# A change to a kernel

A Trainium2 kernel in raw Bass. Each change is traced through the code before it is run; then its result is given, and at the end why.

## The inputs

From the reference program:

~~~python
D_MODEL = 1024
BATCH = 1
SEQ = 256
DEPTH = 1
HEAD_DIM = 64
N_HEADS_MOBA = 8
N_HEADS_SB = 8
W_MOBA = N_HEADS_MOBA * HEAD_DIM
W_SB = N_HEADS_SB * HEAD_DIM
MOBA_BLOCK = 256
MOBA_TOPK = 3
Q_CHUNK = 128
PEER_HEADS = 8
PEER_NKEYS = 128
PEER_N_EXPERTS = PEER_NKEYS * PEER_NKEYS
PEER_QDIM = 256
PEER_HALF = PEER_QDIM // 2
PEER_TOPK = 16
PEER_TOK_CHUNK = 128
RMS_EPS = 1e-6
IN_SPLITS = [W_MOBA, W_MOBA, W_MOBA, W_SB, W_SB, W_SB, D_MODEL, D_MODEL]
IN_WIDTH = sum(IN_SPLITS)
DEPTH_2 = 2
GRID_W = 64
CTX_LEN = 256
N_MIXERS = 3
FFN_HIDDEN = -(-8 * D_MODEL // (3 * 256)) * 256
CONV_WIDTH = 3
MLA_HEADS = D_MODEL // 64
MLA_Q_LORA = 3 * D_MODEL // 4
MLA_KV_LORA = D_MODEL // 4
MLA_NOPE = 64
MLA_ROPE = 32
MLA_V = 64
DIFF_HEADS = 8
DIFF_HEAD_DIM = D_MODEL // (2 * DIFF_HEADS)
ROPE_THETA = 10000.0
NORM_EPS = 1e-6
Q_BLOCK = 128
_drawn_inputs = setup_inputs
def setup_inputs(seed=0):
    out = dict(first_inputs(seed))
    for name, value in second_inputs(seed + 1).items():
        if name != "x":
            out[name + "_2"] = value
    return out
def setup_inputs(seed=0):
    import zlib
    import numpy as np
    out = dict(_drawn_inputs(seed))
    spreads = {}
    factors = {'norm1_g': 3.566,
     'norm2_g': 2.682,
     'final_norm_g': 4.859,
     'ctx_2': 4.269,
     'norm_mix_g_2': 4.061,
     'norm_ffn_g_2': 19.633,
     'conv_b_2': 32.649,
     'mla_q_norm_g_2': 31.418,
     'mla_kv_norm_g_2': 42.054,
     'mla_qn_nope_g_2': 41.968,
     'mla_qn_rope_g_2': 64.0,
     'mla_kn_nope_g_2': 51.268,
     'mla_kn_rope_g_2': 52.587}
    for name, (base, spread) in spreads.items():
        noise = np.random.default_rng([zlib.crc32(name.encode()), seed]).standard_normal(out[name].shape)
        drawn = base * np.exp(spread * noise) if base else spread * noise
        out[name] = jnp.asarray(drawn.astype(out[name].dtype))
    for name, factor in factors.items():
        out[name] = (out[name] * factor).astype(out[name].dtype)
    return out
~~~

## The kernel

This version passes the check below. Parts that the changes do not touch are left out, as marked.

~~~python
from contextlib import ExitStack
import numpy as np
import concourse.bass as bass
from concourse import mybir
P = 128
T = 256
D = 1024
KD = D // P
HID = 2816
KH = HID // P
HEADS = 8
DH = 64
PH, KEYS, TOPK = 8, 128, 16
MH, NOPE, ROPE, MV = 16, 64, 32, 64
# ... lines 15 to 28 left out
AX = mybir.AxisListType
def firsts(table):
    out, at = {}, 0
    for name, n in table:
        out[name] = at
        at += n
    return out
HALVES = 2 * HEADS
MODS = 24
FIRST = 6
# ... lines 39 to 54 stand in the diff
EARLY = [("qkv", 0)]
for _s in range(1, FIRST):
    EARLY += [("qkv", _s)] + mod_turns(_s - 1)
for _s in range(HALVES + 3):
    for _j in beat_mods(_s)[:1]:
        EARLY += mod_turns(_j)
    if _s in BEAT:
        EARLY.append(chunk_name(BEAT[_s]))
    for _j in beat_mods(_s)[1:]:
        EARLY += mod_turns(_j)
    if _s >= 4 and _s % 2 == 0:
        EARLY.append(("pair", (_s - 4) // 2))
    if 2 <= _s < HALVES + 2:
# ... lines 68 to 71 left out
MLAG = 2
MATT = []
for _s in range(MH + MLAG + 1):
    if 0 <= _s - MLAG < MH:
        MATT += [("turn", 2 * (_s - MLAG)), ("turn", 2 * (_s - MLAG) + 1)]
    if _s >= MLAG + 2 and _s % 2 == 0:
        MATT.append(("pair", (_s - MLAG - 2) // 2))
# ... lines 79 to 90 left out
def layer0(s, first):
    ups = [(f"up_{s}", 22, 22)] if s == "lat" else [("up_ctx", 24, UP_FIRST), ("turn_p", 0, 2), ("up_rest", 0, 22 - UP_FIRST)]
    outs = [("conv_out_ctx", 4, 4)] if s == "ctx" else [("conv_outs", 0, len(CONV_OUTS)), ("conv_out_lat", 4, 0)]
    return first + outs + [(f"ffnnorm_{s}", 0, 1)] + ups + [(f"down_{s}", 11, 4)]
SECOND = 8
PEER = [("peer_q", 0), ("turn_x2", 0), ("turn_x2", 1), ("peer_scores", 0), ("peer_q", 1), ("peer_scores", SECOND)]
PEER += [("peer_q", _s) for _s in range(2, 6)] + [("peer_scores", 1), ("peer_scores", 2)]
PEER += [("peer_q", 6), ("peer_q", 7)] + [("peer_scores", _g) for _g in range(3, 8)]
# ... lines 99 to 105 stand in the diff
STREAMS = ["norm1", "norm2", "ffnnorm_lat", "mixnorm1_lat", "ffnnorm1"]
STAGES = ([("turn_x", 0, 4), ("norm1", 0, 1), ("vectors", 0, 2), ("early", 0, len(EARLY)), ("qkv", 12, 0),
           ("gates", 8, 0), ("outs", 0, len(OUTS)), ("out_moba", 2, 0), ("out_sb", 2, 0), ("mixes", 0, len(MIXES)), ("mix", 4, 0),
           ("norm2", 0, 1), ("turn_keys", 0, 4), ("mod_turn", 0, 1),
           ("peer", 0, len(PEER)), ("peer_q", RING_Q, 0)]
# ... lines 111 to 120 left out
PLACE |= {x: GROUP["mixes"] + n for n, x in enumerate(MIXES)} | {x: GROUP["conv_outs"] + n for n, x in enumerate(CONV_OUTS)}
# ... lines 122 to 125 left out
RUNS = [("qkv", 20), ("mix", 4), ("peer_q", 2), ("conv_in_lat", 12), ("up_lat", 33), ("up_1", 33)]
LOGGED = ["mixnorm1_ctx", "ffnnorm_lat", "mixnorm1_lat", "ffnnorm1"]
NORM_RUNS = ["qkv", "peer_q", "conv_in_lat", "up_lat", "up_1"]
RUN_OF = {"qkv": ("qkv", 0), "gates": ("qkv", 12), "mix": ("mix", 0), "peer_q": ("peer_q", 0), "conv_in_lat": ("conv_in_lat", 0), "up_lat": ("up_lat", 0), "down_lat": ("up_lat", 22),
# ... lines 130 to 132 left out
for _run, _n in RUNS:
    SPLIT_BEFORE[_run] = list(_count)
# ... lines 135 to 137 left out
GROUPS_P = SLOTS_P // TOPK
# ... lines 139 to 143 left out
def rows_by(by, n):
    return sum(1 for m in range(n) if by(m))
def by_tensor(n):
    return not by_vector(n)
CTX_AT = ([("scores", 2, 0), ("query", 6, 2), ("query", 7, 4), ("scores", 3, 4)]
          + [("scores", _g, 6) for _g in range(4, 8)]
          + [("conv_in", _s, 8 + 4 * _s) for _s in range(12)] + [("convolve", _g, 52 + 3 * _g) for _g in range(4)]
# ... lines 151 to 156 left out
UP_COLS = [D, D, HID - 2 * D]
def deep_out(kind, s):
    if kind == "conv_in":
        return 4 * (s // 4), D
    if kind == "conv_out":
        return 0, D
# ... lines 163 to 190 left out
    axis, half = ROPE // 2, ROPE // 4
# ... lines 192 to 216 left out
def program(nc, w, consts_dram, out_dram):
    with ExitStack() as ctx:
        def sb(name, shape, dt=F32):
            return ctx.enter_context(nc.sbuf_tensor(name, shape, dt))
        def sem(name):
            return ctx.enter_context(nc.semaphore(name))
        bank = [ctx.enter_context(nc.psum_tensor(f"bank{b}", [P, 512], F32)) for b in range(BANKS)]
        wide = [ctx.enter_context(nc.psum_tensor(f"wide{b}", [P, 1024], F32)) for b in range(2)]
        sbank = [wide[b // 2][:, 512 * (b % 2):512 * (b % 2) + 512] for b in range(4)]
# ... lines 226 to 231 left out
        cvec = sb("cvec", [P, KD, 32])
# ... lines 233 to 236 left out
        h_ctx = sb("h_ctx", [P, KD, T])
# ... lines 238 to 248 left out
        top_scratch = sb("top_scratch", [P, 288])
        rows_m = sb("rows_m", [P, D])
        big = sb("big", [P, 10368])
        big_at = nc.sbuf_base - 4 * 10368
        more = sb("more", [P, 18432])
        more_at = nc.sbuf_base - 4 * 18432
        def over(name, shape, at):
            return nc.alloc_sbuf_tensor_at(name, shape, F32R, offset=at)
        def view(a, at, *dims, dt=None):
            n = int(np.prod(dims))
            if dt is BF16:
                v = a[:, at:at + n // 2].bitcast(BF16)
            elif dt is not None:
                v = a[:, at:at + n].bitcast(dt)
            else:
                v = a[:, at:at + n]
            names = "abcd"[:len(dims)]
            return v.rearrange(f"p ({' '.join(names)}) -> p {' '.join(names)}",
                               **{x: d for x, d in zip(names, dims)})
# ... lines 268 to 271 left out
        logit = view(more, 12288, 3, PACK)
        prob = view(more, 14848, 3, PACK)
        expo = view(more, 16384, 3, PACK)
        soft = [rstd[:, c, 0:PACK] for c in range(2)] + [view(more, 17920, PACK)]
# ... lines 276 to 278 left out
        x_tok = view(more, 9472, 2, D)
        ctx_tok = view(big, 0, 2, D)
        masks = view(more, 13824, 2 * PACK)
        vrows = view(more, 13568, P)
        brows = view(more, 13696, P)
        pq = view(big, 0, 16, T)
        keys_t = view(big, 4096, 16, P)
        keys = view(more, 14848, 16, P)
        x2_tok = view(big, 8320, 2, D)
        score = view(more, 14336, 2, 16, P)
        top = view(top_scratch, 0, 2, TOPK)
        top_i = view(top_scratch, 32, 2, TOPK, dt=U32)
        top_f = view(top_scratch, 64, 2, TOPK)
        best = view(top_scratch, 96, TOPK)
# ... lines 293 to 299 stand in the diff
        eq = std[:, 1, 256:512].rearrange("p (k m) -> p k m", k=TOPK)
        diags = ([rstd[:, 1, P * j:P * j + P] for j in range(4)] + [rstd[:, 0, T + P * j:T + P * j + P] for j in range(2)]
                 + [std[:, 0, T + P * j:T + P * j + P] for j in range(2)])
        ubuf = [view(more, D * j, D) for j in (12, 13, 2, 3, 4, 5)]
        vbuf = [view(more, D * j, D) for j in (6, 7, 0, 1, 8, 9, 10, 11)]
# ... lines 305 to 310 stand in the diff
        onesg = rows_m[:, :].rearrange("p (k n) -> p k n", k=KD)
        cproj = view(big, 0, 24, T)
        z = view(big, 6144, KD, T + 2)
        hid = view(big, 0, KH, T)
        w_hi = [over(f"high_weights{b}", [P, SLOT], more_at + 4 * SLOT * ((b - CHUNK["conv_in_lat"]) % SLOTS))
                for b in range(SLOTS)]
# ... lines 317 to 328 left out
        kcat = view(more, 0, MH, 2 * T)
        vmla = view(more, 8192, 4, MH * MV)
        o_mla = view(more, 12288, KD, T)
        mprob = [view(more, 14336, 2, 2 * T), view(more, 15360, 2, 2 * T), view(big, 7296, 2, 2 * T)]
        mprob_t = [view(more, 16384, 4, T), view(more, 17408, 4, T), view(big, 8320, 4, T)]
        kvlat_sq = view(more, 12288, 2, 2 * T)
        kpe_sq = view(more, 13312, 2 * T)
        qlat_sq = view(more, 13824, 6, T)
        key_sq = view(more, 15360, 2, 2 * T)
        nope_sq, rope_sq = view(more, 12288, 2, 2 * T), view(sq.rearrange("p k t -> p (k t)"), 0, 2, T)
        roped = view(sq.rearrange("p k t -> p (k t)"), 512, 2, T)
        turned = view(sq.rearrange("p k t -> p (k t)"), 1024, 2, T)
        side = [sbank[2], sbank[3]]
        h_tok = view(big, 8320, 2, D)
# ... lines 343 to 387 left out
        s_soft_exp = sem("softmax_exp_done")
        s_arg = sem("stick_argument_ready")
        s_mod_used = sem("modulation_weights_used")
        s_mod_left = sem("modulation_rows_copied")
        m_landed = [sem(f"modulation_weights_landed{j}") for j in range(3)]
# ... lines 393 to 399 stand in the diff
        s_gated = sem("gates_ready")
        s_mixed = sem("mixed_ready")
        s_mix_hi = sem("high_mixed_ready")
        s_mix_lo = sem("split_mixed_ready")
        s_shift = sem("peer_shifted_ready")
# ... lines 405 to 428 left out
        s_cvec = sem("conditioning_ready")
# ... lines 430 to 451 left out
        def steps(eng, first, count, size=4):
            runs = count // size
            if runs >= 2:
                with eng.Fori(0, runs) as i:
                    for s in range(size):
                        yield i * size + (first + s), first + s, i
            else:
                runs = 0
            for s in range(runs * size, count):
                yield first + s, first + s, 0
# ... lines 462 to 479 left out
        def wait_side_full(eng, x):
            eng.wait_ge(side_full[side_bank(x)], SIDE.index(x) // 2 + 1)
        def wait_side_free(eng, x):
            eng.wait_ge(side_free[side_bank(x)], SIDE.index(x) // 2 + 1)
        def wait_emptied(eng, stage, s, i=0):
            g = group(stage, s)
            eng.wait_ge(free[g % BANKS], i + (g // BANKS + 2))
# ... lines 487 to 498 left out
        def at(a, n, lo, size):
# ... lines 500 to 508 left out
        def _(sp):
# ... lines 510 to 515 left out
            def load_wide(stage, m, n, kt=KD, cols=WIDE, first=0):
                mv = m.rearrange("(k p) n -> p k n", p=P)
                for j, s, i in steps(sp, 0, n):
                    load(stage, s, i, mv[:, :, bass.ds(j * cols + first, cols)], (kt, cols))
            def load_deep(stage, m, n):
                mv = m.rearrange("(k p) n -> p k n", p=P)
# ... lines 522 to 525 left out
            def load_columns(stage, first, m, lo, cols):
                mv = m.rearrange("(k p) n -> p k n", p=P)
# ... lines 528 to 544 left out
            def load_layer0(s, first):
                mv = w["conv_w_in_2"][0].rearrange("(k p) n -> p k n", p=P)
                for c in range(2):
                    load(first, c, 0, mv[:, :, c * WIDE:(c + 1) * WIDE], (KD, WIDE))
                sp.wait_ge(v_landed[(SLOTS_P - 1) % VBUFS], 16 * ((SLOTS_P - 1) // VBUFS + 1))
                for j, c, i in steps(sp, 2, 10):
                    load(first, c, i, mv[:, :, bass.ds(j * WIDE, WIDE)], (KD, WIDE))
                load_wide(f"conv_out_{s}", w["conv_w_out_2"][0], 4)
                load_ffn(f"up_{s}", f"down_{s}", 0)
            for b in range(SLOTS):
                sp.sem_inc(w_free[b], 1)
# ... lines 556 to 566 left out
            load_wide("gates", w["w_in"][0], 8, first=12 * WIDE)
            for stage, key in (("out_moba", "w_out_moba"), ("out_sb", "w_out_sb")):
                mv = w[key][0].rearrange("(k p) n -> p k n", p=P)
                for s in range(2):
                    load(stage, s, 0, mv[:, :, s * 512:(s + 1) * 512], (4, 512))
            wait_emptied(sp, "pair", HALVES // 2 - 1)
            sp.dma_start(ctx_tok, w["ctx_2"][0].rearrange("(a p) d -> p a d", p=P)).then_inc(s_context, 16)
            load_wide("mix", w["w_mix_out"][0], 4)
# ... lines 575 to 588 left out
            mv = w["mla_w_in_2"][0].rearrange("(k p) n -> p k n", p=P)
            load("mla_in", 0, 0, mv[:, :, QLAT:QLAT + KVLAT], (KD, KVLAT))
            load("mla_in", 1, 0, mv[:, :, QLAT + KVLAT:QLAT + KVLAT + ROPE], (KD, ROPE))
            for s in range(3):
                load("mla_in", 2 + s, 0, mv[:, :, WIDE * s:WIDE * s + WIDE], (KD, WIDE))
            mv = w["mla_w_kv_up_2"][0].rearrange("(k p) n -> p k n", p=P)
            kvv = mv
            for s, pairs in KV_CHUNKS[0:2]:
                load("heads", s, 0, mv[:, :, 256 * pairs[0]:256 * pairs[-1] + 256], (2, 256 * len(pairs)))
            mv = w["mla_w_q_up_2"][0].rearrange("(k p) n -> p k n", p=P)
            for s in range(8):
                load("heads", 2 + s, 0, mv[:, :, 2 * QH * s:2 * QH * (s + 1)], (6, 2 * QH))
# ... lines 601 to 605 left out
                t, half = g // 2, g % 2
                sp.wait_ge(s_out_ready, g + 1)
                sp.dma_start(out_dram[0][t * P:t * P + P, 512 * half:512 * half + 512],
                             h_tok[:, t, 512 * half:512 * half + 512]).then_inc(s_out, 16)
            sp.wait_ge(s_out, 64)
# ... lines 611 to 638 stand in the diff
                    .then_inc(landed, 16)
            def fetch_u(n):
                if n % TOPK == 0:
                    pool.wait_ge(s_group, n // TOPK + 1)
                if n >= UBUFS:
# ... lines 644 to 659 left out
            mv = w["mod_w_2"][1].rearrange("(k p) n -> p k n", p=P)
            for part in range(MOD_PARTS):
                wait_full(pool, "conv_in_lat", 3 + 2 * part)
                nc.gpsimd.dma_start(bubble_w[part], mv[:, 2 * part:2 * part + 2, 5 * D:6 * D]).then_inc(s_bubble, 16)
            for g in range(4):
                wait_full(pool, "down_lat", g)
            for n in range(4):
                rows = slice((96, 32, 64, 0)[n], (96, 32, 64, 0)[n] + 32)
                nc.gpsimd.memset(q[rows, n::4, :], 0.0).then_inc(s_kcat, 1)
                pool.wait_ge(s_kcat, n + 1)
            pool.wait_ge(s_kpe, 1)
            for half in range(2):
                rows = slice(64 - 64 * half, 128 - 64 * half)
                nc.gpsimd.tensor_copy(kcat[rows, half::2, :], kpe[rows, :].unsqueeze(1).to_broadcast([64, MH // 2, 2 * T]))\
# ... lines 674 to 676 left out
        def _(pe):
# ... lines 678 to 696 left out
            def turns(stage, g, pieces):
                wait_free(pe, stage, g)
                b = bank[bank_of(stage, g)]
                for col, src in pieces:
                    n, m = src.shape[0], src.shape[1]
                    mm = nc.tensor.transpose(b[0:m, col:col + n], src, ident[0:n, 0:n])
                mm.then_inc(full[bank_of(stage, g)], 1)
            def norm(stage):
                pe.wait_ge(s_sq, SUMS.index(stage) + 1)
# ... lines 706 to 710 left out
            def norm_stream(stage):
                wait_free(pe, stage, 0)
                b = bank[bank_of(stage, 0)]
                for g in range(4):
                    pe.wait_ge(s_bank_sq, 4 * STREAMS.index(stage) + g + 1)
# ... lines 716 to 718 left out
            def three(out, hi, lo, b, cut, start, stop, high=None, **more_args):
                high = w_hi[b] if high is None else high
                first = nc.tensor.matmul(out, cut(high), hi, start=start, stop=False, **more_args)
# ... lines 722 to 724 left out
            def product_split(stage, i, s, n=None):
# ... lines 726 to 729 left out
                for m in range(2):
                    for k in range(KD):
                        if n is not None and m == 0:
                            pe.wait_ge(s_x_lo, KD * n + k + 1)
                        first, mm = three(
# ... lines 735 to 776 left out
            def down_chunk_tokens(stage, j, s, i, first, last, banks=range(4)):
# ... lines 778 to 781 left out
                for k, g in order:
                    t, half = g // 2, g % 2
                    b = bank_of(stage, g)
                    here = slice(512 * half, 512 * half + 512)
                    hi, lo = (at(a, j * 2 + k, t * P, P) for a in (hid_hi, hid_lo))
                    begun = nc.tensor.matmul(bank[b][:, :], hi, high[:, k, here], start=(first and k == 0), stop=False)
# ... lines 788 to 793 left out
            def ffn_split(up, dn, n):
                down_part = (down_chunk_split, down_chunk_tokens)[n]
                first_pair(up, n + 3)
                if n == 0:
                    pe.wait_ge(s_mod_left, MOD_QUADS)
                    for m in range(4):
                        mm = nc.tensor.matmul(sbank[0][:, 0:16].rearrange("p (h m s) -> p m h s", h=2, m=4)[:, m],
# ... lines 801 to 822 left out
            def down_chunk(stage, j, s, i, first, last):
                wait_weights(pe, stage, s, i)
                wt = ring[slot_of(stage, s)].rearrange("p (k n) -> p k n", k=2)
                for k in range(2):
                    for m in range(KD):
                        b = bank_of(stage, m // 2)
                        mm = nc.tensor.matmul(
                            bank[b][:, (m % 2) * T:(m % 2) * T + T], wt[:, k, m * P:(m + 1) * P],
                            at(hid, j * 2 + k, 0, T),
                            start=(first and k == 0 and m % 2 == 0), stop=(last and k == 1),
                            skip_group_check=True)
                        if m == k == 0:
                            opens(stage, s, mm)
                        if last and k == 1 and m % 2 == 1:
                            mm.then_inc(full[b], 1)
            def mod_chunk(j):
                quad, part = j // MOD_PARTS, j % MOD_PARTS
# ... lines 840 to 848 stand in the diff
                if part == 0 and quad:
                    pe.wait_ge(s_mod_left, quad)
                for k in range(2):
                    for half in range(2):
                        rows = slice(32 * (2 * k + half), 32 * (2 * k + half) + 32)
# ... lines 854 to 859 stand in the diff
                wait_free(pe, "mod_turn", quad)
                b = bank_of("mod_turn", quad)
                for m in range(4):
                    mm = nc.tensor.matmul(bank[b][:, 0:16].rearrange("p (h m s) -> p m h s", h=2, m=4)[:, m],
                                          mrow[:, quad % 2, m * P:(m + 1) * P], sum_halves, start=True, stop=True)
                mm.then_inc(full[b], 1)
# ... lines 866 to 869 left out
            def turn_tokens(stage, src):
                for g in range(4):
                    turns(stage, g, [(256 * a + 128 * t, src[:, t, (2 * g + a) * P:(2 * g + a + 1) * P])
# ... lines 873 to 890 left out
            def qkv_chunk(s):
# ... lines 892 to 898 left out
                for t in range(2):
                    out = bank[bank_of("qkv", s)][:, t * WIDE:(t + 1) * WIDE]
                    here = slice(t * P, (t + 1) * P)
                    for k in range(KD):
                        mm = nc.tensor.matmul(out, x_hi[:, k, here], high[:, k, :], start=(k == 0), stop=False)
                        if t == k == 0:
                            opens("qkv", s, mm)
                        nc.tensor.matmul(out, x_lo[:, k, here], high[:, k, :], start=False, stop=False)
# ... lines 907 to 915 stand in the diff
                    pe.wait_ge(s_cvec, 3)
                if s >= 1:
                    mods(s - 1)
            wait_emptied(pe, "qkv", 3)
            for s in range(HALVES + 3):
                if s < HALVES:
# ... lines 922 to 926 left out
                    for t in range(2):
                        mm = nc.tensor.matmul(sbank[b][:, SEEN[t]],
# ... lines 929 to 941 left out
                if s >= 4 and s % 2 == 0:
# ... lines 943 to 947 left out
                    wait_free(pe, "pair", g)
                    for n in range(2 * g, 2 * g + 2):
                        lo, col = DH * (n % 2), 512 * kind + DH * (n % HEADS)
                        for a in range(2):
                            mm = nc.tensor.matmul(bank[bank_of("pair", g)][lo:lo + DH, P * a:T], vtok[:, a, col:col + DH],
                                                  prob_t[n % 2][:, T * a:T * a + T - P * a], start=(a == 0), stop=(a == 1),
                                                  skip_group_check=True)
                    mm.then_inc(full[bank_of("pair", g)], 1)
                if 2 <= s < HALVES + 2:
# ... lines 957 to 963 left out
            wait_emptied(pe, "pair", HALVES // 2 - 1)
# ... lines 965 to 1031 left out
            def deep_chunk(kind, s, rhs):
                stage = kind + "_ctx"
                first, cols = deep_out(kind, s)
# ... lines 1035 to 1073 left out
            def final_sums(t, ks):
                b = bank[bank_of("mixnorm_lat", 0)]
                for k in ks:
                    for which, by in enumerate((onesg[:, k, :], ones[:, 0:P])):
                        at = T * which + P * t
# ... lines 1079 to 1133 left out
            pe.wait_ge(s_norm, NORMS.index("mixnorm1_ctx") + 1)
# ... lines 1135 to 1283 left out
            for s in range(MH + MLAG + 1):
# ... lines 1285 to 1303 left out
                if s == MH + MLAG:
                    wait_emptied(pe, "mla_attention", MATT.index(("pair", 6)))
                    mla_out_part(0, range(7))
                if s >= MLAG + 2 and s % 2 == 0:
                    pair = (s - MLAG - 2) // 2
                    g = MATT.index(("pair", pair))
                    b = bank[bank_of("mla_attention", g)]
                    for half in range(2):
                        wait_emptied(pe, "mla_attention", MATT.index(("turn", 2 * (2 * pair + 1) + half)))
# ... lines 1313 to 1320 left out
            wait_emptied(pe, "mla_attention", MATT.index(("pair", 7)))
# ... lines 1322 to 1338 left out
        def _(act):
            for b in range(BANKS):
                act.sem_inc(free[b], 1)
            def start(dst, src):
                nc.scalar.dma_start(dst, src).then_inc(s_vectors, 16)
# ... lines 1344 to 1358 left out
            def leave(stage, g, dst, i=0, cols=slice(0, 512), rows=slice(0, P), func=ACT.Copy, scale=1.0, bias=None):
                wait_full(act, stage, g, i)
                b = bank_of(stage, g)
                src = bank[b][rows, cols]
                if len(dst.shape) == 3:
                    src = src.rearrange("p (a n) -> p a n", a=dst.shape[1])
                more_args = {} if bias is None else {"bias": bias}
                nc.scalar.activation(dst, src, func, scale=scale, **more_args).then_inc(free[b], 1)
            def leaves(stage, n, dst, per=2, **kw):
                for j, s, i in steps(act, 0, n):
                    where = bass.ds(j * per, per) if not isinstance(j, int) else slice(j * per, j * per + per)
                    leave(stage, s, dst[:, where, :], i, **kw)
            def squares(stage, g, ready):
                ready(act, g)
                here = slice(2 * g, 2 * g + 2)
# ... lines 1374 to 1376 left out
            def inverse_root(stage, d):
                leave(stage, 0, std[:, 0, 0:T], cols=slice(0, T), func=ACT.Ln, scale=1.0 / d, bias=eps)
                wait_emptied(act, stage, 0)
                nc.scalar.activation(rstd[:, 0, 0:T], std[:, 0, 0:T], ACT.Exp, scale=-0.5).then_inc(s_norm_root, 1)
            def root(stage, d, width=T, rows=slice(0, P), slot=0):
                leave(stage, 0, std[rows, slot, 0:width], cols=slice(0, width), rows=rows,
                      func=ACT.Sqrt, scale=1.0 / d, bias=eps[rows, :])
# ... lines 1384 to 1407 left out
            root("norm1", D)
            leave("vectors", 0, vec[:, :], cols=slice(0, VROWS["end"]))
            leave("vectors", 1, modb[:, :], cols=slice(0, 96))
            high_input(0, None)
            for s in range(1, 3):
                high("qkv", s)
            wait_emptied(act, "vectors", 0)
            act.wait_ge(s_cvec, 1)
# ... lines 1416 to 1424 stand in the diff
                for quad in turned_after(j):
                    leave_modulation(quad)
            def leave_modulation(quad):
                layer, m = quad // (MOD_QUADS // 2), 8 * (quad % (MOD_QUADS // 2))
                leave("mod_turn", quad, mod[:, layer, m:m + 8, :], cols=slice(0, 16))
            def leave_chunk(c):
# ... lines 1431 to 1434 left out
                elif n < 4:
                    leave("qkv", s, qk[:, 8 * kind + 2 * n:8 * kind + 2 * n + 2, :], scale=DH ** -0.5 if n < 2 else 1.0)
                else:
                    at = 512 * kind + 256 * (n - 4)
                    leave("qkv", s, vtok[:, :, at:at + 256])
            for s in range(FIRST):
                high("qkv", s + 3)
                leave_chunk(s)
                if s >= 1:
                    mod_rows(s - 1)
            nc.scalar.preload_act_table_set("natural_log_exp_and_others")
            for s in range(HALVES + 3):
                for j in beat_mods(s)[:1]:
                    mod_rows(j)
                if s < HALVES:
# ... lines 1450 to 1460 left out
                if HEADS < s <= HALVES:
# ... lines 1462 to 1466 left out
                for j in beat_mods(s)[1:]:
                    mod_rows(j)
                if s >= 4 and s % 2 == 0:
                    leave("pair", (s - 4) // 2, o_t[:, (s - 4) // 2, :], cols=slice(0, T))
                if 2 <= s < HALVES + 2:
                    leave("turn", s - 2, prob_t[(s - 2) % 2], cols=slice(0, PACK))
# ... lines 1473 to 1477 left out
                nc.scalar.activation(here, here, ACT.Sigmoid).then_inc(s_gated, 1)
            for n in range(4):
                if n < 3:
                    high("mix", n)
                for g in ((), (0, 1), (2, 3), ())[n]:
# ... lines 1483 to 1488 stand in the diff
            root("mixnorm_ctx", D)
            for g in range(4):
                squares("norm2", g, lambda eng, g: wait_emptied(eng, "mix", g))
                if g == 1:
                    mod_rows(43)
                if g < 2:
                    high("peer_q", g)
            root("norm2", D)
# ... lines 1497 to 1503 left out
            def scores(g):
                if g in (0, SECOND):
                    at = 2 if g == SECOND else 0
                    leave("peer_scores", g, score[:, 0, at:at + 2, :], cols=slice(P * at, P * at + 2 * P))
# ... lines 1508 to 1515 left out
            def ctx_part(kind, s):
# ... lines 1517 to 1523 left out
                if kind == "norm":
                    root("ffnnorm_ctx", D)
                if kind == "up" and s % 8 == 3:
                    first, cols = deep_out("up", s)
                    for g in range(cols // WIDE):
                        leave("up_ctx", first + g, hid[:, s - 3 + 2 * g:s - 1 + 2 * g, :], func=ACT.Silu)
# ... lines 1530 to 1617 left out
            def square(stage, g, dst, scale, done, cols=slice(0, 512)):
                wait_full(act, stage, g)
                src = bank[bank_of(stage, g)][:, cols]
                if len(dst.shape) == 3:
                    src = src.rearrange("p (a n) -> p a n", a=dst.shape[1])
                nc.scalar.activation(dst, src, ACT.Square, scale=scale).then_inc(done, 1)
# ... lines 1624 to 1630 left out
            def side_root(x, width=2 * T):
# ... lines 1632 to 1637 left out
                act.wait_ge(side_free[side_bank(x)], SIDE.index(x) // 2 + 2)
# ... lines 1639 to 1650 left out
            def kv_pair(n):
# ... lines 1652 to 1657 left out
                blocks, at = 4 // len(pairs), 128 * pairs[0]
# ... lines 1659 to 1673 left out
            for s in range(MH + MLAG + 1):
                if s < MH:
                    act.wait_ge(s_soft_in, HALVES + s + 1)
# ... lines 1677 to 1686 left out
                if s >= MLAG + 2 and s % 2 == 0:
                    pair = (s - MLAG - 2) // 2
# ... lines 1689 to 1708 left out
        def _(v):
            for b in range(4):
                v.sem_inc(sc_free[b], 1)
            for b in range(2):
                v.sem_inc(side_free[b], 1)
            v.sem_inc(s_hid, 2)
            nc.vector.memset(cvec[:, :, :], 0.0).then_inc(s_cvec, 1)
            counted = [0]
            def settle(instruction):
                counted[0] += 1
                instruction.then_inc(s_step, 1)
                v.wait_ge(s_step, counted[0])
# ... lines 1721 to 1724 left out
            def squares_ctx():
                tt(sq[:, :, :], h_ctx[:, :, :], h_ctx[:, :, :], ALU.mult).then_inc(s_sq, 1)
            def norm_ctx(stage, layer, i):
                if stage in LOGGED:
                    v.wait_ge(s_norm_root, LOGGED.index(stage) + 1)
# ... lines 1730 to 1739 left out
                v.wait_ge(s_norm, NORMS.index(stage) + 1)
# ... lines 1741 to 1745 left out
            def norm_split(n, stage, gain, shift=None):
                if n == 0:
                    v.sem_inc(s_sq_free, 1)
                if stage in LOGGED:
                    v.wait_ge(s_norm_root, LOGGED.index(stage) + 1)
# ... lines 1751 to 1755 left out
                for k in range(KD + 1):
                    if k < KD:
                        nc.vector.scalar_tensor_tensor(lat(k), h_lat[:, k, :], gain(k), rstd[:, 0, 0:T],
                                                       ALU.mult, ALU.mult).then_inc(s_scaled, 1)
# ... lines 1760 to 1770 left out
                v.sem_inc(s_norm, 1)
# ... lines 1772 to 1777 left out
            def hidden_split(up, dn, n):
                for j, s, i in steps(v, 0, 11, 2):
# ... lines 1780 to 1785 left out
                    tt(raw, raw, bank[b][:, :].rearrange("p (a t) -> p a t", a=2), ALU.mult).then_inc(free[b], 1)
# ... lines 1787 to 1812 left out
            def hidden_pair(k, gate_bank, up_bank):
# ... lines 1814 to 1817 left out
                tt(here, here, bank[b][:, :].rearrange("p (a t) -> p a t", a=2), ALU.mult).then_inc(free[b], 1)
# ... lines 1819 to 1821 left out
            def convolve_pair(name, s):
# ... lines 1823 to 1839 left out
                tt(cproj[:, here, :], cproj[:, here, :], mid, ALU.mult).then_inc(s_conv, 1)
            for g in range(4):
                wait_emptied(v, "turn_x", g)
                here = slice(2 * g, 2 * g + 2)
                tt(sq[:, here, :], h_lat[:, here, :], h_lat[:, here, :], ALU.mult).then_inc(s_bank_sq, 1)
# ... lines 1845 to 1861 left out
            def front(n):
# ... lines 1863 to 1873 left out
                else:
                    if n - 3 >= HEADS:
                        v.wait_ge(s_prob_s, n - 3 - HEADS + 1)
                    tt(logit[:, c], scores, strict, ALU.add).then_inc(sc_free[b], 1)
# ... lines 1878 to 1908 left out
            for n, stage in enumerate(("out_moba", "out_sb")):
                v.wait_ge(s_gated, n + 1)
                for g in range(4):
# ... lines 1912 to 1914 left out
                    tt(here, here, bank[b][:, :].rearrange("p (a t) -> p a t", a=2), ALU.mult).then_inc(free[b], 1)
                    wait_emptied(v, stage, g)
                    if n == 1:
                        both = gate[:, 2 * g:2 * g + 2, :]
                        tt(both, both, here, ALU.add).then_inc(s_mixed, 1)
                        if g >= 1:
                            low_mixed(g - 1)
                        if g == 1:
                            low("mix", 1)
                if n == 0:
                    low("mix", 0)
            low_mixed(3)
            low("mix", 2)
            modulation(0)
            for g in range(4):
                wait_emptied(v, "turn_ctx", g)
            squares_ctx()
            low("mix", 3)
            for g in range(4):
                wait_full(v, "mix", g)
                b = bank_of("mix", g)
                here = h_lat[:, 2 * g:2 * g + 2, :]
                tt(here, here, bank[b][:, :].rearrange("p (a t) -> p a t", a=2), ALU.add).then_inc(free[b], 1)
                if g == 0:
                    norm_ctx("mixnorm_ctx", 0, 0)
                elif g < 3:
                    low("peer_q", g - 1)
            wait_all_emptied(v, "mix", 4)
            norm_split(1, "norm2", lambda k: vcol("norm2", k))
            def choose(g, at):
                rows = [score[:, g // PH, 2 * (g % PH) + b, :] for b in range(2)]
                if at == 0:
                    wait_emptied(v, "peer_scores", scores_of(g))
                    for b in range(2):
                        last = nc.vector.max(top[:, b, 0:8], rows[b])
                    settle(last)
                    for b in range(2):
                        nc.vector.max_index(top_i[:, b, 0:8], top[:, b, 0:8], rows[b])
                        last = nc.vector.match_replace(rows[b], top[:, b, 0:8], rows[b], -3.4e38)
                    settle(last)
                    for b in range(2):
                        last = nc.vector.max(top[:, b, 8:16], rows[b])
                    settle(last)
                    for b in range(2):
                        last = nc.vector.max_index(top_i[:, b, 8:16], top[:, b, 8:16], rows[b])
                    settle(last)
                if at == 1:
                    nc.vector.tensor_copy(top_f, top_i)
                    settle(tt(cand.rearrange("p (i j) -> p i j", i=TOPK), spread_last(top[:, 0], TOPK),
                              top[:, 1].unsqueeze(1).to_broadcast([P, TOPK, TOPK]), ALU.add))
                    settle(nc.vector.max(best[:, 0:8], cand))
                    nc.vector.max_index(pos[:, 0:8], best[:, 0:8], cand)
                    settle(nc.vector.match_replace(cand, best[:, 0:8], cand, -3.4e38))
                    settle(nc.vector.max(best[:, 8:16], cand))
                if at == 2:
                    settle(nc.vector.max_index(pos[:, 8:16], best[:, 8:16], cand))
                    nc.vector.tensor_scalar(part[:, 0], pos, 4, None, ALU.logical_shift_right)
                    settle(nc.vector.tensor_scalar(part[:, 1], pos, 15, None, ALU.bitwise_and))
                    settle(nc.vector.tensor_copy(part_f, part))
# ... lines 1974 to 1980 stand in the diff
            def pair(b):
# ... lines 1982 to 1988 stand in the diff
                settle(nc.vector.tensor_scalar(gates_p[:, TOPK * g:TOPK * g + TOPK], shifted[:, g],
                                               sums[:, 1, g:g + 1], None, ALU.mult))
            def weigh(quad):
                v.wait_ge(s_gelu, quad + 1)
                lo = 4 * (quad % 4)
                tt(wts[:, lo:lo + 4], gelus[:, lo:lo + 4], gates_p[:, 4 * quad:4 * quad + 4], ALU.mult)\
                    .then_inc(s_wts, 1)
            def add_row(n):
# ... lines 1997 to 2003 left out
                if n % P == 1:
                    if n > P:
                        v.wait_ge(s_vsum, 2 * (n // P))
                    done = nc.vector.tensor_scalar(vsum, row, wt, None, ALU.mult)
                else:
                    v.wait_ge(s_vadd, rows_by(by_vector, n))
                    done = nc.vector.scalar_tensor_tensor(vsum, row, wt, vsum, ALU.mult, ALU.add)
                done.then_inc(s_vadd, 1)
            def add_first_tile():
                for g in range(2):
# ... lines 2014 to 2016 left out
                    tt(here, here, bank[b][:, :].rearrange("p (k n) -> p k n", k=4), ALU.add).then_inc(free[b], 1)
            def add_last_tile():
                for c in range(2):
                    v.wait_ge(s_pturn, 1 + c)
                    here = h_lat[:, 4 * c:4 * c + 4, P:2 * P]
                    tt(here, here, wide[1][:, 512 * c:512 * c + 512].rearrange("p (k n) -> p k n", k=4), ALU.add)\
                        .then_inc(s_padd, 1)
            def final_gains():
                wait_emptied(v, "turn_p", 1)
                fin = vec[:, VROWS["final"]:VROWS["final"] + KD]
                tt(gfin[:, 0, :], fin, gmod[:, 0, 0, :, 0], ALU.mult)
                settle(tt(gfin[:, 1, :], fin, fin, ALU.mult))
                settle(nc.vector.tensor_scalar(gfin[:, 1, :], gfin[:, 1, :], EPS, None, ALU.add))
                for k in range(KD):
                    last = nc.vector.tensor_scalar(onesg[:, k, :], ones[:, 0:P], gfin[:, 1, k:k + 1], None, ALU.mult)
                last.then_inc(s_gfin, 1)
            def ctx_part(kind, s):
                if kind == "convolve":
                    convolve_pair("ctx", 8 + s)
                if kind == "conv_out" and s == 3:
                    residual("conv_out_ctx", 0, 0, h_ctx, 1)
# ... lines 2038 to 2040 left out
                if kind == "down" and s == 10:
                    residual("down_ctx", 0, 1, h_ctx, 1)
# ... lines 2043 to 2047 left out
            for at in range(4):
                choose(0, at)
            choose(1, 0)
            to_choose = [(g, at) for g in range(2, GROUPS_P) for at in range(4)]
# ... lines 2052 to 2116 left out
            v.wait_ge(s_norm_root, LOGGED.index("mixnorm1_lat") + 1)
            for k in range(KD):
                nc.vector.scalar_tensor_tensor(lat(k), h_lat[:, k, :], gmod[:, 1, 0, k, 0:1], rstd[:, 0, 0:T],
                                               ALU.mult, ALU.mult).then_inc(s_lat_scaled, 1)
# ... lines 2121 to 2134 left out
            v.sem_inc(s_kpe_n, 1)
            def rotate(x, here, spare):
                wait_side_full(v, x)
                b = side_bank(x)
                tt(spare, side[b][:, 0:T], sin, ALU.mult).then_inc(side_free[b], 1)
                settle(tt(here, here, cos, ALU.mult))
            rotate("kpe_turn", kpe[:, T:2 * T], turned[:, 0, :])
            tt(kpe[:, T:2 * T], kpe[:, T:2 * T], turned[:, 0, :], ALU.add).then_inc(s_kpe, 1)
# ... lines 2143 to 2146 left out
            def kv_pair(n):
# ... lines 2148 to 2153 left out
                v.sem_inc(s_kn, 1)
            def last_key_pair(part):
                n = MH // 2 - 1
                by = inverse_root(("key_mean", n))
                wait_emptied(v, "kv", 2 * n)
                rows, h = ((slice(0, NOPE), 2 * n), (slice(NOPE, P), 2 * n + 1))[part]
# ... lines 2160 to 2164 left out
            for i in range(QUADS):
# ... lines 2166 to 2176 left out
                v.sem_inc(s_roped, 1)
# ... lines 2178 to 2180 left out
                for row, h in ((0, 1), (32, 3), (64, 0), (96, 2)):
                    rows = slice(row, row + ROPE)
# ... lines 2183 to 2214 left out
            for g in range(4):
# ... lines 2216 to 2219 left out
                tt(scaled_out[:, g, :], bank[b][:, :], gate_row[:, half, :], ALU.mult).then_inc(free[b], 1)
                wait_emptied(v, "down_1", g)
                tt(here, here, scaled_out[:, g, :], ALU.add).then_inc(s_out_ready, 1)
# ... lines 2223 to 2242 left out
~~~

## The check

Each version is built for the chip and then run in the instruction-level simulator with its race detector on. The run must end, and the outputs must be finite and agree with the reference within bounds. A version can fail by a data race, a semaphore race, a deadlock, NaN or inf, wrong values, a read of memory that it has not written, or a refusal by the build. The simulator fills memory that was never written with NaN and refuses most reads of bytes that still belong to an earlier tile.

## Change 1, to the kernel above

~~~diff
--- before.py
+++ after.py
@@ -39,16 +39,22 @@
 BEAT = dict(zip([0, 1, 2, 3, 4, 5, 6, 7, 8, 10, 11, 13, 14, 16], range(FIRST, 20)))
 MOD_PARTS = 4
 MOD_QUADS = 2 * MODS // MOD_PARTS
+POOL_MODS = list(range(32, 44))
 LATE_MODS = list(range(40, 44))
-LATE_BUFFER = dict(zip(LATE_MODS, [0, 1, 0, 1]))
+SUM_AT = {39: 8, 40: 9, 43: 10}
 BUBBLE_MODS = list(range(44, 48))
-def late_landed(j):
-    return 16 * sum(1 for m in LATE_MODS if m <= j and LATE_BUFFER[m] == LATE_BUFFER[j])
+def mods_used(j):
+    if j in SUM_AT:
+        return POOL_MODS[0] + list(SUM_AT).index(j) + 1
+    return j + 1 if j < POOL_MODS[0] else j + 1 - len(POOL_MODS) + len(SUM_AT)
 def chunk_name(c):
     return ("qkv", c) if c < 12 else ("gates", c - 12)
 def beat_mods(s):
     return [j for j in (FIRST - 1 + 2 * s, FIRST + 2 * s) if j < LATE_MODS[0]]
 def turned_after(j):
+    late = {37: [], 40: [8]}
+    if j in late:
+        return late[j]
     return [(j - 5) // MOD_PARTS] if j >= 5 and j % MOD_PARTS == 1 else []
 def mod_turns(j):
     return [("mod_turn", q) for q in turned_after(j)]
@@ -99,7 +105,7 @@
 RING_Q = 6
 def scores_of(g):
     return SECOND if g == 1 else g // 2
-MIXES = [("turn_ctx", _g) for _g in range(4)] + mod_turns(41) + [("mix", 0), ("mixnorm_ctx", 0), ("mix", 1), ("mix", 2), ("mix", 3)]
+MIXES = mod_turns(40) + [("turn_ctx", _g) for _g in range(4)] + mod_turns(41) + [("mix", 0), ("mixnorm_ctx", 0), ("mix", 1), ("mix", 2), ("mix", 3)]
 CONV_OUTS = [("conv_out_lat", 0), ("mixnorm1_ctx", 0)] + [("conv_out_lat", _s) for _s in range(1, 4)]
 NORMS = ["norm1", "mixnorm_ctx", "norm2", "ffnnorm_ctx", "mixnorm_lat", "mixnorm1_ctx", "ffnnorm_lat", "ffnnorm1"]
 SUMS = ["mixnorm_ctx", "ffnnorm_ctx", "mixnorm1_ctx"]
@@ -293,7 +299,7 @@
         pos = view(top_scratch, 112, TOPK, dt=U32)
         part = view(top_scratch, 128, 2, TOPK, dt=U32)
         part_f = view(top_scratch, 160, 2, TOPK)
-        pick = view(top_scratch, 192, 2, TOPK)
+        picked = view(top_scratch, 192, 2, TOPK)
         chosen = view(top_scratch, 224, TOPK)
         sums = view(top_scratch, 240, 2, GROUPS_P)
         cand = std[:, 1, 0:256]
@@ -305,6 +311,8 @@
         mod_w = [a.rearrange("p k t -> p (k t)").rearrange("p (k n) -> p k n", k=2) for a in (ncon, sq[:, :, :], h_ctx[:, :, :])]
         late_w = [view(more, 12288, 2, D), view(big, 8192, 2, D)]
         bubble_w = [view(more, 12288 + 2 * D * j, 2, D) for j in range(3)] + [view(big, 8320, 2, D)]
+        pool_sum = [h_ctx[:, :, :].rearrange("p k t -> p (k t)")[:, 0:D], view(more, 16896, D)]
+        pick = view(top_scratch, 0, 2, 32)
         mrow = rows_m[:, :].rearrange("p (j n) -> p j n", j=2)
         vsums = [rows_m[:, :].rearrange("p (k t) -> p k t", k=4), nlat[:, 0:4, :]]
         query_w = [view(big, 6144, KD, WIDE), sq[:, :, :]]
@@ -393,7 +401,9 @@
         s_bubble = sem("second_gate_weights_landed")
         s_last_turn = sem("second_gate_turned")
         s_last_mod = sem("second_gate_copied")
-        late_landed_at = [sem(f"late_modulation_weights_landed{j}") for j in range(2)]
+        pool_landed = [sem(f"pool_modulation_weights_landed{j}") for j in range(4)]
+        s_pool_step = sem("pool_modulation_step")
+        s_pool_sum = sem("pool_modulation_summed")
         s_sq_free = sem("squares_free")
         s_prob_v = sem("probs_ready_by_vector")
         s_prob_s = sem("probs_ready_by_scalar")
@@ -611,28 +621,61 @@
         N_VECTORS = 16 * 16
         @block.gpsimd
         def _(pool):
-            for j in range(BUBBLE_MODS[0]):
-                if j == 1:
-                    pool.wait_ge(s_sq_free, 1)
-                late = j >= LATE_MODS[0]
-                if j == LATE_MODS[0]:
-                    wait_emptied(pool, "pair", HALVES // 2 - 1)
-                if late:
-                    for m in LATE_MODS:
-                        if m < j and LATE_BUFFER[m] == LATE_BUFFER[j]:
-                            last = m
-                    if j >= LATE_MODS[2]:
-                        pool.wait_ge(s_mod_used, last + 1)
-                elif j >= 3:
-                    pool.wait_ge(s_mod_used, j - 2)
+            def mod_source(j):
                 quad, part = j // MOD_PARTS, j % MOD_PARTS
                 mv = w["mod_w_2"][j // MODS].rearrange("(k p) n -> p k n", p=P)
                 at = D * (quad % (MOD_QUADS // 2))
-                src = mv[:, 2 * part:2 * part + 2, at:at + D]
-                if late:
-                    nc.gpsimd.dma_start(late_w[LATE_BUFFER[j]], src).then_inc(late_landed_at[LATE_BUFFER[j]], 16)
+                return mv[:, 2 * part:2 * part + 2, at:at + D]
+            stepped = [0]
+            def settle(instruction):
+                stepped[0] += 1
+                instruction.then_inc(s_pool_step, 1)
+                pool.wait_ge(s_pool_step, stepped[0])
+            settle(nc.gpsimd.memset(pick, 0.0))
+            for v in range(2):
+                settle(nc.gpsimd.memset(pick[:, v, v:v + 1], 1.0))
+            for j in range(POOL_MODS[0]):
+                if j == 1:
+                    pool.wait_ge(s_sq_free, 1)
+                if j >= 3:
+                    pool.wait_ge(s_mod_used, j - 2)
+                nc.gpsimd.dma_start(mod_w[j % 3], mod_source(j)).then_inc(m_landed[j % 3], 16)
+            def own(j):
+                return 2 + j % 2 if j >= LATE_MODS[0] else j % 2
+            own_w = [mod_w[0], mod_w[1], late_w[0], late_w[1]]
+            def load_own(j):
+                if j < POOL_MODS[2]:
+                    pool.wait_ge(s_mod_used, j - 1)
+                if j == LATE_MODS[0]:
+                    wait_emptied(pool, "pair", HALVES // 2 - 1)
+                nc.gpsimd.dma_start(own_w[own(j)], mod_source(j)).then_inc(pool_landed[own(j)], 16)
+            def sum_own(j):
+                quad, part = j // MOD_PARTS, j % MOD_PARTS
+                first = LATE_MODS[0] if j >= LATE_MODS[0] else POOL_MODS[0]
+                pool.wait_ge(pool_landed[own(j)], 16 * ((j - first) // 2 + 1))
+                total = pool_sum[quad // 10]
+                if part == 0 and quad == 9:
+                    pool.wait_ge(s_mod_used, mods_used(39))
+                rows = [own_w[own(j)][:, k, :] for k in range(2)]
+                for k in range(2):
+                    settle(nc.gpsimd.tensor_scalar(rows[k], rows[k], cvec[:, 2 * part + k, 0:1], None, ALU.mult))
+                if part == 0:
+                    settle(nc.gpsimd.tensor_tensor(total, rows[0], rows[1], ALU.add))
                 else:
-                    nc.gpsimd.dma_start(mod_w[j % 3], src).then_inc(m_landed[j % 3], 16)
+                    settle(nc.gpsimd.tensor_tensor(rows[0], rows[0], rows[1], ALU.add))
+                    settle(nc.gpsimd.tensor_tensor(total, total, rows[0], ALU.add))
+                if part == MOD_PARTS - 1:
+                    pool.sem_inc(s_pool_sum, 1)
+            pool.wait_ge(s_cvec, 3)
+            load_own(32)
+            load_own(33)
+            for j in POOL_MODS:
+                sum_own(j)
+                if j + 2 < LATE_MODS[0] or j >= LATE_MODS[0] and j + 2 in POOL_MODS:
+                    load_own(j + 2)
+                if j == 37:
+                    load_own(40)
+                    load_own(41)
             def fetch(table, n, dst, landed):
                 at = bass.IndirectOffsetOnAxis(ap=idx[:, n:n + 1], axis=0)
                 nc.gpsimd.indirect_dma_start(out=dst, out_offset=None, in_=w[table][0], in_offset=at)\
@@ -840,9 +883,6 @@
                 if j >= BUBBLE_MODS[0]:
                     buffer = bubble_w[part]
                     pe.wait_ge(s_bubble, 16 * MOD_PARTS)
-                elif j >= LATE_MODS[0]:
-                    buffer = late_w[LATE_BUFFER[j]]
-                    pe.wait_ge(late_landed_at[LATE_BUFFER[j]], late_landed(j))
                 else:
                     buffer = mod_w[j % 3]
                     pe.wait_ge(m_landed[j % 3], 16 * (j // 3 + 1))
@@ -854,6 +894,15 @@
                         mm = nc.tensor.matmul(sbank[3][rows, :], cvec[:, 2 * part + k, :],
                                               buffer[:, k, 512 * half:512 * half + 512],
                                               start=(part == 0), stop=(part == MOD_PARTS - 1))
+                mm.then_inc(s_mod_used, 1)
+            def mod_sum(quad):
+                pe.wait_ge(s_pool_sum, quad - POOL_MODS[0] // MOD_PARTS + 1)
+                pe.wait_ge(s_mod_left, quad)
+                for v in range(2):
+                    for half in range(2):
+                        rows = slice(32 * (2 * v + half), 32 * (2 * v + half) + 32)
+                        mm = nc.tensor.matmul(sbank[3][rows, :], pick[:, v, :], pool_sum[quad // 10][:, 512 * half:512 * half + 512],
+                                              start=True, stop=True)
                 mm.then_inc(s_mod_used, 1)
             def mod_turn(quad):
                 pe.wait_ge(s_mod_left, quad + 1)
@@ -907,9 +956,12 @@
                         mm = nc.tensor.matmul(out, x_hi[:, k, here], low[:, k, :], start=False, stop=(k == KD - 1))
                 mm.then_inc(full[bank_of("qkv", s)], 1)
             def mods(j):
-                mod_chunk(j)
+                if j < POOL_MODS[0]:
+                    mod_chunk(j)
                 for quad in turned_after(j):
                     mod_turn(quad)
+                if j in SUM_AT:
+                    mod_sum(SUM_AT[j])
             for s in range(FIRST):
                 qkv_chunk(s)
                 if s == 1:
@@ -1416,9 +1468,9 @@
             for s, name in enumerate(("c", "c_ctx")):
                 nc.scalar.activation(cvec[:, :, s], vec[:, VROWS[name]:VROWS[name] + 8], ACT.Silu).then_inc(s_cvec, 1)
             def mod_rows(j):
-                quad = j // MOD_PARTS
-                if j % MOD_PARTS == MOD_PARTS - 1:
-                    act.wait_ge(s_mod_used, j + 1)
+                quad = SUM_AT.get(j, j // MOD_PARTS)
+                if j in SUM_AT or j % MOD_PARTS == MOD_PARTS - 1 and j not in POOL_MODS:
+                    act.wait_ge(s_mod_used, mods_used(j))
                     if quad >= 2:
                         wait_full(act, "mod_turn", quad - 2)
                     nc.scalar.activation(mrow[:, quad % 2, :], sbank[3], ACT.Copy).then_inc(s_mod_left, 1)
@@ -1483,6 +1535,7 @@
                     act.wait_ge(s_mixed, g + 1)
                     here = slice(2 * g, 2 * g + 2)
                     nc.scalar.activation(x_hi[:, here, :], gate[:, here, :], ACT.Copy).then_inc(s_mix_hi, 1)
+            mod_rows(40)
             leaves("turn_ctx", 4, h_ctx)
             mod_rows(41)
             high("mix", 3)
@@ -1974,7 +2027,7 @@
                     pair(0)
                 if at == 3:
                     pair(1)
-                    settle(nc.vector.scalar_tensor_tensor(chosen, pick[:, 0], float(KEYS), pick[:, 1],
+                    settle(nc.vector.scalar_tensor_tensor(chosen, picked[:, 0], float(KEYS), picked[:, 1],
                                                           ALU.mult, ALU.add))
                     nc.vector.tensor_copy(idx[:, TOPK * g:TOPK * g + TOPK], chosen).then_inc(s_group, 1)
                     tt(shifted[:, g], best, best[:, 0:1].to_broadcast([P, TOPK]), ALU.subtract).then_inc(s_shift, 1)
@@ -1982,7 +2035,7 @@
                 settle(tt(eq, spread_last(part_f[:, b], TOPK), iota.unsqueeze(1).to_broadcast([P, TOPK, TOPK]),
                           ALU.is_equal))
                 settle(tt(eq, eq, top_f[:, b].unsqueeze(1).to_broadcast([P, TOPK, TOPK]), ALU.mult))
-                settle(nc.vector.tensor_reduce(pick[:, b], eq, AX.X, ALU.add))
+                settle(nc.vector.tensor_reduce(picked[:, b], eq, AX.X, ALU.add))
             def share(g):
                 v.wait_ge(s_pexp, g + 1)
                 settle(nc.vector.reciprocal(sums[:, 1, g:g + 1], sums[:, 0, g:g + 1]))
~~~

### Trace

1. The hunks, in order.
- Tables: `POOL_MODS` = 32..43, `SUM_AT` = {39: 8, 40: 9, 43: 10}, `mods_used`; `turned_after(37)` = [] and `turned_after(40)` = [8].
- `MIXES` gains `("mod_turn", 8)` at its head; later groups move one bank.
- The Vector view `pick` (words 192..223 of `top_scratch`) becomes `picked`.
- New `pool_sum` (first 1024 words of `h_ctx`; `more` 16896..17919) and a new `pick` (words 0..63 of `top_scratch`).
- Semaphores: two removed; `pool_landed[0..3]`, `s_pool_step` and `s_pool_sum` added.
- GpSimd: fills `pick`, loads chunks 0..31 as before, then loads, scales and sums chunks 32..43.
- TensorE: the late branch goes; `mod_sum` writes `sbank[3]`; `mods` is reordered.
- ScalarE: `mod_rows` follows `SUM_AT`; `mod_rows(40)` is added before the `turn_ctx` copies.
- Vector: renames.

2. `s_mod_used`. `mod_chunk` increments it for j = 0..31, giving 32. The sums give 33, 34 and 35, and `mods_used(39)`, `(40)`, `(43)` = 33, 34, 35. For j = 47 the wait is 48 − 12 + 3 = 39, and chunks 44..47 bring 36..39. All increments come from matmuls, which complete in program order. The counts agree.

3. Loads 32 and 33. `POOL_MODS[2]` = 34. `load_own(32)` waits for 31, so chunk 30, the last TensorE reader of `mod_w[0]`, is done. `load_own(33)` waits for 32, covering chunk 31 in `mod_w[1]`. Loads 34..39 follow `sum_own(j)`, whose every instruction is settled. Each buffer has one DMA in flight on its own semaphore. The waits `16 * ((j - first) // 2 + 1)` are 16 for 32/33, 64 for 38/39, 16 for 40/41 and 32 for 42/43.

4. `pool_sum[0]` lies on `mod_w[2]` (`h_ctx`). Its last chunk is 29, and GpSimd has seen 32 ≥ 30 before `sum_own(32)` writes. Part 0 writes `total` without reading it. Quad 9 reuses it only after `pool.wait_ge(s_mod_used, mods_used(39))` = 33, the increment on the last matmul of `mod_sum(8)`.

5. Can that wait form a cycle? `mod_sum(8)` runs in `mods(39)`, beat s = 17 (`beat_mods(17)` = [39]). It needs `s_pool_sum` ≥ 1 (after `sum_own(35)`) and `s_mod_left` ≥ 8 (copy of quad 7 in `mod_rows(31)`, s = 13). GpSimd then runs 36 and 37, and `load_own(40)` waits for pair 7 to be emptied, at s = 18 on ScalarE. ScalarE before that needs only 33, in `mod_rows(39)`. TensorE's `mods(37)` is now empty. Pair 7 does not depend on quad 9, so no cycle forms.

6. Order of `mod_turn` in the bank rotation. Quad 7 turns at j = 33. Quad 8 moves from `EARLY` to `MIXES[0]`, and quad 9 stays at `mod_turns(41)`. `mods(40)` runs `mod_turn(8)` (needs `s_mod_left` ≥ 9, given at s = 17), then `mod_sum(9)` (needs `s_pool_sum` ≥ 2). ScalarE's `mod_rows(40)` waits for 34, copies quad 9 into `mrow[:, 1]` after `wait_full` of turn 7, then leaves quad 8. The TensorE lines that call `mods(40)`..`mods(43)` are left out. The tables imply `mods(40)` precedes the `turn_ctx` turns, matching the ScalarE placement.

7. Does the copy into `h_ctx` overwrite `pool_sum[0]` under `mod_sum(9)`? `leaves("turn_ctx", 4, h_ctx)` follows `mod_rows(40)`, whose wait for 34 is the completion of that matmul. GpSimd's last write there precedes `s_pool_sum` = 2. The wait for 34 closes it.

8. Does ScalarE block on something behind itself? `mod_rows(40)` needs `mods(40)`, whose inputs are earlier ScalarE copies and GpSimd's chunks 38 and 39, released by pair 7. Group `MIXES[0]` needs its bank freed by an `out_sb` group on Vector, which waits on `s_gated`, incremented earlier on ScalarE. None of these lies behind `mod_rows(40)`.

9. `mod_w[1]` is `sq`, now in use until `sum_own(39)`, after pair 7. The next printed writer is `squares_ctx()`, after `wait_emptied(v, "turn_ctx", g)`. Those copies follow the wait for 34, which follows `s_pool_sum` ≥ 2. `mod_w[0]` is `ncon`, read and written until `sum_own(38)`; its definition is left out. `norm_ctx("mixnorm_ctx")` comes after the same waits. The passing code released `mod_w[0]` only after chunk 39 at s = 17; the new use ends somewhat later, within the mix stage.

10. `pool_sum[1]`, words 16896..17919 of `more`, overlaps `expo` (from 16384). It is first written in `sum_own(40)`, after GpSimd's wait on pair 7, which follows the last probabilities. `keys` spans 14848..16895 and `score` spans 14336..18431, which overlaps. `score` is written by ScalarE's `scores(g)`, after `mod_rows(43)`, whose wait for 35 covers the read in `mod_sum(10)`. The ring `w_hi` lies over `more` from `more_at`; `SLOT` and `SLOTS` are left out. The views at 9472 and 12288 are used in the same phase, which suggests the ring ends lower.

11. `late_w`. The old waits for chunks 42 and 43 on TensorE use are replaced by the settles. The old release was `s_mod_used` ≥ 44 seen by ScalarE in `mod_rows(43)`; now it is 35, which follows `s_pool_sum` ≥ 3 and so all GpSimd accesses. Later writers include `x2_tok` (8320..) and `ubuf`, both in the peer stage.

12. New `pick`. GpSimd writes words 0..63 before anything else, each memset settled. TensorE reads it after `s_pool_sum`. Vector's `top` and `top_i` overwrite words 0..63 in `choose(0, 0)` after `wait_emptied(v, "peer_scores", ...)`, a ScalarE copy later than `mod_rows(43)`. The last read is therefore complete.

13. Values. `pick[:, v, :]` is [128, 32] with ones in column v. The matmul sums `total` over partitions into row v of quadrant 2v + half, each quadrant its own group with `start=True`. The old layout put k in quadrant 2k + half with vector s in row s, and `sum_halves` added over k. The new layout repeats the `cvec[..., 0]` sum: row 0 of quadrants 0 and 1, row 1 of quadrants 2 and 3. If `sum_halves` takes row s of both k blocks, each s column gets exactly one copy, the other row being zero. So both columns hold the `c` result. Quads 8, 9 and 10 are layer 1, column blocks 2, 3 and 4. Is the `c_ctx` column needed there? In the last layer the context supplies only keys and values through shift and scale (quads 6 and 7), so quads 8..10 serve latent tokens only. The readers of `mod` are left out.

14. Legality. GpSimd touches SBUF only, fp32 throughout, and waits for `s_cvec` ≥ 3 before reading `cvec`. The settles give waits between these Pool instructions; the Trainium skill, GPSIMD Engine Reference, requires one where a Pool instruction reads partitions that a different core wrote in the preceding one. Three more semaphores net (6 added, 2 removed makes four) is small against the 256 on the core, of which some are reserved. `pool.sem_inc(s_pool_sum, 1)` comes after a completed settle. Contention with Vector on the shared port blocks but does not corrupt.

15. Weighing. No fault is shown by the printed lines. The riskiest accesses are GpSimd's use of `pool_sum[0]` over `h_ctx`, closed by `act.wait_ge(s_mod_used, mods_used(j))` in `mod_rows(40)`, and the prolonged use of `ncon` and `pool_sum[1]`, whose aliases are partly left out. A data race there is the remaining risk; a pass is the likelier outcome.

Verdict before the run: it passes the check (chance of passing: 62 in 100).

### Result

The version passed the check. It also gave the right result on a Trainium2 chip.

## Why change 1 passed

A near version was refused by the build:

~~~text
ValueError: I-709: Engine Pool is invalid for TensorScalarPtr instruction. Must be DVE. A scalar_tensor_tensor runs only on the Vector engine (DVE), and the compiler refuses the program. Use nc.vector.scalar_tensor_tensor
  line 2291, in kernel: program(nc, w, consts, out)
  line 622, in program: @block.gpsimd
  line 671, in _: sum_own(j)
  line 664, in sum_own: settle(nc.gpsimd.scalar_tensor_tensor(total, rows, by, total, ALU.mult, ALU.add))
~~~

From that version to this one:

~~~diff
--- before.py
+++ after.py
@@ -657,10 +657,12 @@
                 if part == 0 and quad == 9:
                     pool.wait_ge(s_mod_used, mods_used(39))
+                rows = [own_w[own(j)][:, k, :] for k in range(2)]
                 for k in range(2):
-                    rows, by = own_w[own(j)][:, k, :], cvec[:, 2 * part + k, 0:1]
-                    if part == k == 0:
-                        settle(nc.gpsimd.tensor_scalar(total, rows, by, None, ALU.mult))
-                    else:
-                        settle(nc.gpsimd.scalar_tensor_tensor(total, rows, by, total, ALU.mult, ALU.add))
+                    settle(nc.gpsimd.tensor_scalar(rows[k], rows[k], cvec[:, 2 * part + k, 0:1], None, ALU.mult))
+                if part == 0:
+                    settle(nc.gpsimd.tensor_tensor(total, rows[0], rows[1], ALU.add))
+                else:
+                    settle(nc.gpsimd.tensor_tensor(rows[0], rows[0], rows[1], ALU.add))
+                    settle(nc.gpsimd.tensor_tensor(total, total, rows[0], ALU.add))
                 if part == MOD_PARTS - 1:
                     pool.sem_inc(s_pool_sum, 1)
~~~

Change 1 moves the scaling and summing of chunks 32..43 onto GpSimd, so each new instruction in `sum_own` had to be legal on Pool. The near version fused multiply and add in `nc.gpsimd.scalar_tensor_tensor(total, rows, by, total, ALU.mult, ALU.add)`, and the build refused it. The rule comes from the message: `scalar_tensor_tensor` runs only on the Vector engine. The message names "TensorScalarPtr", yet the passing version keeps a pointer scalar in `nc.gpsimd.tensor_scalar(rows[k], rows[k], cvec[:, 2 * part + k, 0:1], None, ALU.mult)` and builds, so the refusal concerns the fused form. The passing code scales both rows in place and adds with `nc.gpsimd.tensor_tensor`, giving the same sum.

In-place scaling is safe because each buffer is reloaded before reuse, and `load_own(j + 2)` follows the `settle` waits of `sum_own(j)`.

The riskiest alias is `pool_sum[0]` over `h_ctx`. `mod_rows(40)` waits for `mods_used(40)` = 32 + 1 + 1 = 34, the completion of `mod_sum(9)`, before `leaves("turn_ctx", 4, h_ctx)` writes there. Removing that wait was not run. The chip run gave the right result.

The trace in hindsight. The forecast was right; steps 3, 4 and 7 closed the ordering risks. Step 14 checked memory and dtype, not whether Pool accepts each opcode, where the near version failed.

Step 14, "Three more semaphores net": 4 + 1 + 1 added, 2 removed, net four.
Step 1, "later groups move one bank": `turned_after(37)` = [] takes `("mod_turn", 8)` out of `EARLY` as `MIXES` gains it, so the groups between the two places move back by one and the groups after `MIXES[0]` keep their numbers.
Step 9, "released `mod_w[0]` only after chunk 39 … ends somewhat later": the comparison holds, but the new last use is `sum_own(38)`, placed in "the mix stage" by guess; the code puts it after pair 7.

Steps 6, 9, 10 and 13 rested on left-out lines (`mods(40)` calls, `ncon`, `SLOT`, `sum_halves`, readers of `mod`). The race detector reported none, and correct chip output supports step 13's guess about the `c_ctx` column.

To carry over. When arithmetic moves onto GpSimd, check each opcode against the engine, not only its operands' memory: `scalar_tensor_tensor` is refused there, while `tensor_scalar` with a pointer scalar and `tensor_tensor` built here.
